# A change to a kernel

A Trainium2 kernel in raw Bass for eight cores. Each change is traced through the code before it is run; then its result is given, and at the end why.

## The inputs

From the reference program:

~~~python
D_MODEL = 2048
BATCH = 4
SEQ = 4096
DEPTH = 1
CONV_WIDTH = D_MODEL // 2
CONV_KERNEL = 31
ATTN_WIDTH = D_MODEL - CONV_WIDTH
N_HEADS = 16
HEAD_DIM = ATTN_WIDTH // N_HEADS
MIX_WIDTH = CONV_WIDTH + ATTN_WIDTH
DILATED_PATTERNS = ((128, 1), (512, 4), (2048, 16))
SPLITS = (CONV_WIDTH, CONV_WIDTH, CONV_WIDTH, ATTN_WIDTH, ATTN_WIDTH, ATTN_WIDTH, ATTN_WIDTH)
IN_WIDTH = sum(SPLITS)
SPLIT_POINTS = tuple(int(i) for i in np.cumsum(SPLITS)[:-1])
RMS_EPS = 1e-6
LN_EPS = 1e-5
MASK_VALUE = -1e30
def setup_inputs(seed: int = 0) -> dict:
    key = jax.random.key(seed)
    ks = jax.random.split(key, 13)
    f32 = jnp.float32
    nrm = lambda k, shape, scale: jax.random.normal(k, shape, f32) * scale
    return {
        "x": nrm(ks[0], (BATCH, SEQ, D_MODEL), 1.0),
        "norm_g": 1.0 + nrm(ks[1], (DEPTH, D_MODEL), 0.02),
        "w_in": nrm(ks[2], (DEPTH, D_MODEL, IN_WIDTH), D_MODEL ** -0.5),
        "conv_w": nrm(ks[3], (DEPTH, CONV_KERNEL, CONV_WIDTH), CONV_KERNEL ** -0.5),
        "conv_b": nrm(ks[4], (DEPTH, CONV_WIDTH), 0.01),
        "conv_norm_g": 1.0 + nrm(ks[5], (DEPTH, CONV_WIDTH), 0.02),
        "conv_norm_b": nrm(ks[6], (DEPTH, CONV_WIDTH), 0.01),
        "conv_pw_w": nrm(ks[7], (DEPTH, CONV_WIDTH, CONV_WIDTH), CONV_WIDTH ** -0.5),
        "conv_pw_b": nrm(ks[8], (DEPTH, CONV_WIDTH), 0.01),
        "q_norm_g": 1.0 + nrm(ks[9], (DEPTH, HEAD_DIM), 0.02),
        "k_norm_g": 1.0 + nrm(ks[10], (DEPTH, HEAD_DIM), 0.02),
        "w_out": nrm(ks[11], (DEPTH, MIX_WIDTH, D_MODEL), MIX_WIDTH ** -0.5),
    }
~~~

## The kernel

This version passes the check below. Parts that the changes do not touch are left out, as marked.

~~~python
import numpy as np
import ml_dtypes
from contextlib import ExitStack
import concourse.bass as bass
import concourse.mybir as mybir
from concourse.bass_utils import run_bass_kernel_spmd
F32 = mybir.dt.float32
BF16 = mybir.dt.bfloat16
ALU = mybir.AluOpType
AF = mybir.ActivationFunctionType
D = 2048
S = 4096
NB = 4
TPC = 2048
TB = 1024
IN_W = 7168
COL = dict(val=0, glu=1024, gate=2048, q=3072, k=4096, v=5120, bg=6144)
RMS_EPS = 1e-6
LN_EPS = 1e-5
SB_BASE = 16512
SB_END = 229344
NVT = 45
def by_place(ap):
    return ap.rearrange("p (r j) -> p r j", r=16)
def in_time(ap):
    return ap.rearrange("p (r j) -> p j r", r=16)
def by_time(ap):
    return ap.rearrange("p (j r) -> p r j", r=16)
def sl(start, count, step=1):
    return slice(start, start + (count - 1) * step + 1, step)
class Signal:
    def __init__(self, sem, step, known):
        self.sem, self.step, self.known = sem, step, known
        self.n, self.values = 0, {}
    def tick(self, *key):
        self.n += self.step
        self.values[key] = self.n
        return self.sem, self.step
    def at(self, *key):
        return self.sem, self.known.get(key, 1)
    def now(self):
        return self.sem, self.n
class Signals:
    def __init__(self, nc, es, known):
        self.nc, self.es, self.known, self.all = nc, es, known, {}
    def make(self, name, step=1):
        s = Signal(self.es.enter_context(self.nc.semaphore(name)), step, self.known.get(name, {}))
        self.all[name] = s
        return s
    def table(self):
        return {n: s.values for n, s in self.all.items()}
class Psum:
    def __init__(self, sg, known):
        self.full_sem = [sg.make(f"psum_full{u}").sem for u in range(12)]
        self.free_sem = [sg.make(f"psum_free{u}").sem for u in range(12)]
        self.before, self.place, self.known = [None] * 8, {}, known
        self.uses = [0] * 12
    def take(self, key, unit):
        banks = (unit,) if unit < 8 else (2 * unit - 16, 2 * unit - 15)
        held = {self.before[b] for b in banks if self.before[b]}
        self.uses[unit] += 1
        self.place[key] = (unit, self.uses[unit])
        for b in banks:
            self.before[b] = self.place[key]
        return [(self.free_sem[u], n) for u, n in sorted(held)]
    def unit(self, key):
        return (self.place.get(key) or self.known[key])[0]
    def filled(self, key):
        return self.full_sem[self.unit(key)], 1
    def freed(self, key):
        return self.free_sem[self.unit(key)], 1
    def full(self, key):
        unit, n = self.known.get(key, (8, 1))
        return self.full_sem[unit], n
    def done(self, key):
        unit, n = self.known.get(key, (8, 1))
        return self.free_sem[unit], n
class Mem:
    def __init__(self, nc):
        self.nc, self.n = nc, 0
    def at(self, name, shape, dt, off):
        self.n += 1
        size = int(np.prod(shape[1:])) * (2 if dt == BF16 else 4)
        end = off + (size + 31) // 32 * 32
        assert end <= SB_END, (name, end)
        return self.nc.alloc_sbuf_tensor_at(f"{name}_{self.n}", list(shape), dt, offset=off), end
def build_once(known, known_units):
    nc = bass.Bass("TRN2", target_bir_lowering=False)
    dt_in = lambda name, shape, dt=F32: nc.dram_tensor(name, list(shape), dt, kind="ExternalInput").ap()
# ... lines 90 to 93 left out
    vecq_d = dt_in("vecq", [128, 3, 32])
    pwb_d = dt_in("pwb", [128, 8])
    qkg_d = dt_in("qkg", [128, 2])
    pw_d = dt_in("pw", [1024, 1024])
    w_out = dt_in("w_out", [D, D])
    flag_d = dt_in("flag", [128, 1])
# ... lines 100 to 104 left out
    out_d = nc.dram_tensor("out", [TPC, D], F32, kind="ExternalOutput").ap()
    kT_s = nc.dram_tensor("kT_s", [8, 128, 2 * TPC], BF16, kind="Internal").ap()
    v_s = nc.dram_tensor("v_s", [8, 2, 256, 8, 132], BF16, kind="Internal").ap()
    h_s = nc.dram_tensor("h_s", [128, 16, TB], BF16, kind="Internal").ap()
    u_s = nc.dram_tensor("u_s", [2, 4, 32, 4, 264], BF16, kind="Internal").ap()
    sw_s = nc.dram_tensor("sw_s", [2, 4, 32, 4, 256], BF16, kind="Internal").ap()
    d_s = nc.dram_tensor("d_s", [4, 1, TB], F32, kind="Internal").ap()
    es = ExitStack()
    sg = Signals(nc, es, known)
    P = Psum(sg, known_units)
    mem = Mem(nc)
    pos = SB_BASE
    def keep(name, shape, dt):
        nonlocal pos
        t, pos = mem.at(name, shape, dt, pos)
        return t
# ... lines 121 to 126 left out
    mixT = keep("mixT", [128, 16, TB], BF16)
    ident = keep("ident", [128, 128], BF16)
    onesbd = keep("onesbd", [128, 128], BF16)
    onesq = keep("onesq", [128, 128], BF16)
    identq = keep("identq", [128, 32], BF16)
    taps = keep("taps", [128, 8, 144], BF16)
    vecq = keep("vecq", [128, 3, 32], F32)
    vec05 = keep("vec05", [128, 2, 32], F32)
    vec025 = keep("vec025", [128, 2, 32], F32)
    pwb05 = keep("pwb05", [128, 8], F32)
    qkg = keep("qkg", [128, 2], F32)
    flag = keep("flag", [128, 1], F32)
    u_tail = keep("u_tail", [128, 8, 4, 8], BF16)
    arena = pos
    wkv3 = mem.at("wkv3", [128, 16, 512], BF16, SB_END - 16384)[0]
    htail = mem.at("htail", [128, 16, 32], BF16, SB_END - 16384 - 1024)[0]
    wkv = wbuf + [wkv3]
    masks = mem.at("masks", [128, 4, 1024], BF16, SB_END - 8192)[0]
    def region(specs, start):
        out, p = {}, start
        for name, count, shape, dt in specs:
            ts = []
            for i in range(count):
                t, p = mem.at(name + (str(i) if count > 1 else ""), shape, dt, p)
                ts.append(t)
            out[name] = ts if count > 1 else ts[0]
        return out, p
    NORM_SPEC = [("xt", 3, [128, D], F32), ("xn", 2, [128, D], BF16), ("gbt", 1, [128, D], F32), ("ss", 2, [128, 1], F32),
                 ("rs", 2, [128, 1], F32)]
    KV_SPEC = [("vnat", 1, [128, 8, 8, 2, 66], BF16), ("ksq", 2, [128, TB], BF16), ("kln", 2, [128, TB], F32),
               ("kTo", 2, [128, TB], BF16)]
    kvb, p0 = region(KV_SPEC, arena)
    nb, p1 = region(NORM_SPEC, p0)
    assert p1 <= SB_END - 16384 - 1024
    cvy, py = region([("y", 1, [128, 32, 256], F32)], arena)
    y = cvy["y"]
    gth, pe_ = mem.at("gth", [128, TB], F32, py)
    cvb, pc = region([("ybf", 2, [128, 4, 256], BF16), ("ysq", 2, [128, 4, 256], BF16), ("th", 1, [128, TB], F32),
                      ("ubf", 2, [128, 4, 264], BF16), ("us", 2, [128, 4, 264], BF16), ("wt", 2, [128, 144, 32], BF16)], pe_)
    lnb, pl = region([("th2", 2, [128, 4, 256], F32), ("vp", 2, [128, 4, 256], F32), ("mean", 1, [128, 256], F32),
                      ("tmp", 1, [128, 256], F32), ("rstd", 1, [128, 256], F32), ("swb", 2, [128, 4, 256], BF16),
                      ("swT", 1, [128, 8, TB], BF16)], pe_)
    qb, pq = region([("qsq", 2, [128, TB], BF16), ("qln", 1, [128, TB], F32)], pl)
    assert max(pc, pq) <= SB_END - 8192
    atb, pa = region([("bth", 1, [128, TB], F32), ("inv", 1, [128, TB], F32), ("den", 2, [128, 2, 8], F32),
                      ("rden", 2, [128, 2, 8], F32)], arena)
    otb, _ = region([("xr", 6, [128, 512], F32), ("ot", 4, [128, 512], F32)], pa)
    atb2, pa = region([("kTw", 2, [128, 3 * TB], BF16), ("vt", 2, [128, NVT, 132], BF16), ("pt", 6, [128, 1024], BF16),
# ... lines 175 to 177 left out
    PP = [nc.alloc_psum_tensor(f"PP{i}", [128, 1024], F32) for i in range(4)]
    PPb = [t.bitcast(BF16) for t in PP]
    def bank(b):
        return PP[b // 2][:, (b % 2) * 512:(b % 2) * 512 + 512]
    def bank_bf(b):
        return PPb[b // 2][:, (b % 2) * 1024:(b % 2) * 1024 + 1024].rearrange("p (c t) -> p c t", c=8)
    def pair(key):
        return PP[P.unit(key) - 8]
    ident_in = sg.make("ident_in", 16)
    consts_in = sg.make("consts_in", 16)
    vec05_made = sg.make("vec05_made")
    masks_in = sg.make("masks_in", 16)
    kv_w_in = [sg.make(f"kv_w_in{i}", 16) for i in range(4)]
    w_in_slot = [sg.make(f"w_in{i}", 16) for i in range(3)]
    x_in = [sg.make(f"x_in{i}", 16) for i in range(3)]
    gb_in = sg.make("gb_in", 16)
    s0_ss = sg.make("s0_ss")
# ... lines 195 to 202 left out
    h_stored = sg.make("h_stored", 16)
# ... lines 204 to 213 left out
    stat_added = sg.make("stat_added")
    var_made = sg.make("var_made")
    rstd_ln = sg.make("rstd_ln")
    rstd_made = sg.make("rstd_made")
    y_centred = sg.make("y_centred")
    y_scaled = sg.make("y_scaled")
    th2_made = sg.make("th2_made")
    vp_made = sg.make("vp_made")
    sw_stored = sg.make("sw_stored", 16)
    sw_in = sg.make("sw_in", 16)
    swish_made = sg.make("swish_made")
    gth_made = sg.make("gth_made")
    k_in = [sg.make(f"k_in{i}", 16) for i in range(2)]
    vt_in = [sg.make(f"vt_in{i}", 16) for i in range(2)]
    qsq_made = sg.make("qsq_made")
    qexp_made = sg.make("qexp_made")
    gate_tanh = sg.make("gate_tanh")
    mask_made = sg.make("mask_made")
# ... lines 232 to 248 left out
    def weight(stage, blk, kind, i=0):
        n = order[stage, blk, kind, i]
        return (wpw if kind == "pw" else wbuf)[n % 3], w_in_slot[n % 3].at(n), n
    ORDER = (0, 1, 3, 2)
    HOF = {0: hTB, 1: hTA, 3: hTB, 2: hTA}
# ... lines 254 to 266 left out
    def norm_act(e):
        for it in range(34):
            if it >= 2:
                n = it - 2
                blk, tt = ORDER[n // 8], n % 8
                if n in (16, 24):
                    e.wait_ge(*P.full(("k", ORDER[n // 8 - 2], 7)))
                if n == 24:
                    e.wait_ge(*htail_made.at())
                key = ("tr", n, 0)
                e.wait_ge(*P.full(key))
                e.copy(out=HOF[blk][:, 0:8, tt * 128:tt * 128 + 128], in_=bank_bf(P.unit(key))).then_inc(*P.freed(key))
            if it < 32:
                i = it % 2
                e.wait_ge(*x_in[it % 3].at(it))
                if it >= 2:
                    e.wait_ge(*P.full(("tr", it - 2, 1)))
                e.activation(out=nb["xn"][i][:], in_=nb["xt"][it % 3][:], func=AF.Square,
                             accum_out=nb["ss"][i][:]).then_inc(*s0_ss.tick(it))
                e.wait_ge(*s0_ss.now())
                e.activation(out=nb["rs"][i][:], in_=nb["ss"][i][:], func=AF.Ln, bias=RMS_EPS,
                             scale=1.0 / D).then_inc(*s0_ln.tick(it))
                e.wait_ge(*s0_ln.now())
                e.activation(out=nb["rs"][i][:], in_=nb["rs"][i][:], func=AF.Exp, scale=-0.5).then_inc(*s0_rs.tick(it))
            yield
    def norm_dve(e):
        e.wait_ge(*gb_in.at())
        for it in range(34):
            if it >= 2:
# ... lines 296 to 302 left out
                e.wait_ge(*P.full(key))
                e.tensor_copy(out=HOF[blk][:, 8:16, tt * 128:tt * 128 + 128], in_=bank_bf(P.unit(key))).then_inc(*P.freed(key))
            if 1 <= it <= 32:
                n = it - 1
                e.wait_ge(*s0_rs.at(n))
                e.scalar_tensor_tensor(out=nb["xn"][n % 2][:], in0=nb["xt"][n % 3][:], scalar=nb["rs"][n % 2][:],
                                       in1=nb["gbt"][:], op0=ALU.mult, op1=ALU.mult).then_inc(*s0_xn.tick(n))
            yield
    def norm_pe(e):
# ... lines 312 to 325 left out
    def norm_steps(bg, i, slot):
        if slot % 2 if 0 < i < 3 else i == 0 and slot % 2 == 0:
            next(bg, None)
    def first_steps(bg, cb, tt):
        if tt < 7 if cb == 0 else tt % 2:
            next(bg, None)
    def v_order(i):
        return [(cb, tt) for cb in range(2) for tt in range(8)] if i == 0 else [(cb, tt) for tt in range(8) for cb in range(2)]
    def kv_pe(e, i, bg):
        blk = ORDER[i]
        H = HOF[blk]
# ... lines 337 to 339 left out
        for n, (cb, tt) in enumerate(v_order(i)):
            e.wait_ge(*P.done(("tr", 8 * i + tt, 0)))
            e.wait_ge(*P.done(("tr", 8 * i + tt, 1)))
            if i == 0 and tt == 0:
                e.wait_ge(*kv_w_in[cb].at())
# ... lines 345 to 355 left out
        def proj(hp, half):
            key = ("k", blk, hp)
            if half == 0:
                if i == 0 and hp % 4 == 0:
                    e.wait_ge(*kv_w_in[2 + hp // 4].at())
                for s in P.take(key, 8 + hp % 2):
                    e.wait_ge(*s)
            for c in range(16):
                m = e.matmul(pair(key)[:, half * 512:half * 512 + 512], lhsT=wkv[2 + hp // 4][:, c, (hp % 4) * 128:(hp % 4) * 128 + 128],
                             rhs=H[:, c, half * 512:half * 512 + 512], start=(c == 0), stop=(c == 15))
            if half == 1:
                m.then_inc(*P.filled(key))
# ... lines 368 to 385 left out
    def kv_act(e, i, bg):
        blk = ORDER[i]
        if i == 0:
            for _ in range(3):
                next(bg)
        for cb, tt in v_order(i):
            if i == 0:
                first_steps(bg, cb, tt)
            elif cb == 0:
                norm_steps(bg, i, tt)
            if cb == 0:
                if tt == 0 and i:
                    e.wait_ge(*v_stored.at(ORDER[i - 1]))
                key = ("v", blk, 0, tt)
                e.wait_ge(*P.full(key))
                e.copy(out=kvb["vnat"][:, 0:4, tt, :, 0:64],
                       in_=bank(P.unit(key)).rearrange("p (g h e) -> p g h e", h=2, e=64)).then_inc(*P.freed(key))
        for hp in range(8):
            key, kn, j = ("k", blk, hp), ("kn", blk, hp), hp % 2
            e.wait_ge(*P.full(key))
            if hp >= 2:
                e.wait_ge(*P.full(("kn", blk, hp - 2)))
            e.activation(out=kvb["ksq"][j][:], in_=pair(key)[:], func=AF.Square).then_inc(*ksq_made.tick(blk, hp))
            norm_steps(bg, i, 8 + hp)
            e.wait_ge(*P.full(kn))
            if hp >= 2:
                e.wait_ge(*P.done(("k", blk, hp - 2)))
            elif i:
                e.wait_ge(*P.done(("k", ORDER[i - 1], hp + 6)))
            e.activation(out=kvb["kln"][j][:].rearrange("p (j r) -> p j r", r=16), in_=in_time(pair(kn)[:]), func=AF.Ln,
                         bias=RMS_EPS, scale=1.0 / 64).then_inc(*P.freed(kn))
            e.wait_ge(*P.done(kn))
            e.activation(out=kvb["kln"][j][:], in_=kvb["kln"][j][:], func=AF.Exp, scale=-0.5).then_inc(*kexp_made.tick(blk, hp))
    def kv_dve(e, i, bg):
        blk = ORDER[i]
        vnat = kvb["vnat"]
        ones_v = vnat[:].rearrange("p g t h e -> p (g t h) e")[:, :, 64:66]
        if i == 0:
            for _ in range(3):
                next(bg)
        for cb, tt in v_order(i):
            if i == 0:
                first_steps(bg, cb, tt)
            elif cb == 0:
                norm_steps(bg, i, tt)
            if cb == 1:
                if tt == 0 and i:
                    e.wait_ge(*v_stored.at(ORDER[i - 1]))
                if tt == 0 and i in (0, 2):
                    e.memset(ones_v, 1.0).then_inc(*(ones_set.tick(2) if i else ones_set.tick(0, 0)))
                if tt == 0 and i == 0:
                    e.wait_ge(*consts_in.at())
                    e.wait_ge(*ones_set.now())
                    e.tensor_scalar(out=ones_v, in0=ones_v, scalar1=flag[:, 0:1], scalar2=None,
                                    op0=ALU.mult).then_inc(*ones_set.tick(0))
                key = ("v", blk, 1, tt)
                e.wait_ge(*P.full(key))
                e.tensor_copy(out=vnat[:, 4:8, tt, :, 0:64],
                              in_=bank(P.unit(key)).rearrange("p (g h e) -> p g h e", h=2, e=64)).then_inc(*P.freed(key))
        for hp in range(8):
            key, j = ("k", blk, hp), hp % 2
            norm_steps(bg, i, 8 + hp)
            e.wait_ge(*kexp_made.at(blk, hp))
            if hp >= 2:
                e.wait_ge(*k_stored[j].at(blk, hp - 2))
            elif i:
                e.wait_ge(*k_stored[j].at(ORDER[i - 1], hp + 6))
            e.scalar_tensor_tensor(out=kvb["kTo"][j][:].rearrange("p (j r) -> p j r", r=16), in0=in_time(pair(key)[:]),
                                   scalar=qkg[:, 1:2], in1=kvb["kln"][j][:].rearrange("p (j r) -> p j r", r=16),
                                   op0=ALU.mult, op1=ALU.mult).then_inc(*P.freed(key))
        if i == 1:
            for q in range(4):
                m = e.tensor_copy(out=htail[:, :, 8 * q:8 * q + 8].rearrange("p c (j s) -> p c j s", s=4),
                                  in_=hTA[:].rearrange("p c (s q j) -> p q c j s", q=4, j=64)[:, q, :, 62:64])
            m.then_inc(*htail_made.tick())
    def kv_sp(e, i, bg):
        blk = ORDER[i]
# ... lines 463 to 465 left out
        for cb, tt in v_order(i):
# ... lines 467 to 470 left out
            if i == 2 and cb == 0:
                for half in range(2):
                    e.wait_ge(*P.done(("tr", 23, half)))
                e.dma_start(out=h_s[:, 2 * tt:2 * tt + 2], in_=hTB[:, 2 * tt:2 * tt + 2]
                            ).then_inc(*(h_stored.tick() if tt == 7 else h_stored.tick(tt)))
        e.wait_ge(*ones_set.at(i // 2 * 2))
        for cb, tt in v_order(i):
            e.wait_ge(*P.done(("v", blk, cb, tt)))
        for h in range(2):
            e.dma_start(out=v_s[:, h, blk * 64:blk * 64 + 64].rearrange("g j t e -> j g (t e)"),
                        in_=kvb["vnat"][64 * h:64 * h + 64].rearrange("p g t h e -> p g (t h e)")
                        ).then_inc(*(v_stored.tick(blk) if h else v_stored.tick(blk, 0)))
        for hp in range(8):
            norm_steps(bg, i, 8 + hp)
            e.wait_ge(*P.done(("k", blk, hp)))
            e.dma_start(out=kT_s[hp, :, blk * TB:(blk + 1) * TB],
                        in_=kvb["kTo"][hp % 2][:]).then_inc(*k_stored[hp % 2].tick(blk, hp))
    def of_phase(ap, q):
        return ap.rearrange("p (s q j) -> p q j s", q=4, j=64)[:, q]
    def by_steps(ap):
        return ap.rearrange("p (j s) -> p s j", s=4)
    def conv_pe(e, blk):
        def proj(kind, c, u):
            wb, w_ok, n = weight("conv", blk, kind, c // 4)
            e.wait_ge(*w_ok)
            key = (kind, blk, c)
            for s in P.take(key, u):
                e.wait_ge(*s)
            for half in range(2):
                for ck in range(16):
                    m = e.matmul(pair(key)[:, half * 512:half * 512 + 512], lhsT=wb[:, ck, (c % 4) * 128:(c % 4) * 128 + 128],
                                 rhs=hTA[:, ck, half * 512:half * 512 + 512], start=(ck == 0), stop=(ck == 15))
            m.then_inc(*P.filled(key))
            w_last[n] = key
        def halo(wi):
            for kind, name, b in (("hv", "val", 4), ("hg", "glu", 5)):
                wb, w_ok, n = weight("conv", blk, name, wi)
                e.wait_ge(*w_ok)
                key = (kind, wi)
                for s in P.take(key, b):
                    e.wait_ge(*s)
                for j in range(4):
                    for ck in range(16):
                        m = e.matmul(bank(b)[:, 32 * j:32 * j + 32], lhsT=wb[:, ck, j * 128:(j + 1) * 128],
                                     rhs=htail[:, ck, :], start=(ck == 0), stop=(ck == 15))
                m.then_inc(*P.filled(key))
        def conv(c):
            key = ("cv", blk, c)
            for s in P.take(key, 10):
                e.wait_ge(*s)
            e.wait_ge(*u_in[c % 2].at(blk, c))
            e.wait_ge(*wt_made.at(blk, c))
            wt = cvb["wt"][c % 2][:].rearrange("k (x p) c -> k x (p c)", p=4)
            for g in range(4):
                for d in range(9):
                    m = e.matmul(pair(key)[:, 256 * g:256 * g + 256], lhsT=wt[:, 9 * g + d, :],
                                 rhs=cvb["us"][c % 2][:, g, 8 - d:264 - d], start=(d == 0), stop=(d == 8))
            m.then_inc(*P.filled(key))
        def stats(c):
            for kind, tile, ok, b in (("S", "ybf", ybf_made, 6), ("Q", "ysq", ysq_made, 7)):
# ... lines 531 to 567 left out
        for co in range(8):
# ... lines 569 to 577 left out
    def conv_act(e, blk):
        if blk == 2:
            e.wait_ge(*v_stored.at(2))
            e.wait_ge(*k_stored[0].at(2, 6))
            e.wait_ge(*k_stored[1].at(2, 7))
        else:
            e.wait_ge(*mixb_made.at(2, 7, 1))
        def squares(c):
            e.wait_ge(*P.done(("cv", blk, c)))
            if c >= 2:
                e.wait_ge(*stat_added.at(blk, c - 2))
            e.copy(out=cvb["ybf"][c % 2][:], in_=y[:, 4 * c:4 * c + 4, :]).then_inc(*ybf_made.tick(blk, c))
            e.activation(out=cvb["ysq"][c % 2][:], in_=y[:, 4 * c:4 * c + 4, :], func=AF.Square).then_inc(*ysq_made.tick(blk, c))
        def gate(c):
            e.wait_ge(*P.full(("gate", blk, c)))
            if c:
                e.wait_ge(*P.done(("gate", blk, c - 1)))
            e.activation(out=gth[:], in_=pair(("gate", blk, c))[:], func=AF.Tanh, scale=0.5).then_inc(*gth_made.tick(blk, c))
        for c in range(8):
            if c:
                e.wait_ge(*u_made.at(blk, c - 1))
            if blk == 2 and c % 4 == 0:
                wi = c // 4
                e.wait_ge(*P.full(("hg", wi)))
                e.activation(out=cvb["th"][:, 0:128], in_=bank(5)[:, 0:128], func=AF.Tanh, scale=0.5).then_inc(*P.freed(("hg", wi)))
                e.wait_ge(*P.done(("hv", wi)))
            e.wait_ge(*P.full(("glu", blk, c)))
            e.activation(out=cvb["th"][:], in_=pair(("glu", blk, c))[:], func=AF.Tanh,
                         scale=0.5).then_inc(*P.freed(("glu", blk, c)))
            if c:
                squares(c - 1)
        gate(0)
        gate(1)
        squares(7)
        gate(2)
        e.wait_ge(*P.done(("Q", blk)))
        e.activation(out=lnb["rstd"][:], in_=lnb["tmp"][:], func=AF.Ln, bias=LN_EPS).then_inc(*rstd_ln.tick(blk))
        e.wait_ge(*rstd_ln.now())
        e.activation(out=lnb["rstd"][:], in_=lnb["rstd"][:], func=AF.Exp, scale=-0.5).then_inc(*rstd_made.tick(blk))
        for c in range(8):
            i = c % 2
            if c >= 2:
                e.wait_ge(*swish_made.at(blk, c - 2))
            e.wait_ge(*y_scaled.at(blk, c))
            for g in range(4):
                n = 4 * c + g
                m = e.activation(out=lnb["th2"][i][:, g, :], in_=y[:, n, :], func=AF.Tanh, scale=vec05[:, 0, n:n + 1],
                                 bias=vec05[:, 1, n:n + 1])
            m.then_inc(*th2_made.tick(blk, c))
            for g in range(4):
                n = 4 * c + g
                m = e.activation(out=lnb["vp"][i][:, g, :], in_=y[:, n, :], func=AF.Identity, scale=vec025[:, 0, n:n + 1],
                                 bias=vec025[:, 1, n:n + 1])
            m.then_inc(*vp_made.tick(blk, c))
            if c < 5:
                gate(3 + c)
    def conv_dve(e, blk):
        if blk == 2:
            e.wait_ge(*v_stored.at(2))
            e.wait_ge(*k_stored[0].at(2, 6))
            e.wait_ge(*k_stored[1].at(2, 7))
        def tap_weights(c):
            if c >= 2:
                e.wait_ge(*P.full(("cv", blk, c - 2)))
            e.tensor_tensor(out=cvb["wt"][c % 2][:], in0=identq[:].unsqueeze(1).to_broadcast([128, 144, 32]),
                            in1=taps[:, c, :].unsqueeze(2).to_broadcast([128, 144, 32]), op=ALU.mult).then_inc(*wt_made.tick(blk, c))
        def taken(c):
            e.wait_ge(*P.full(("cv", blk, c)))
            e.tensor_tensor(out=y[:, 4 * c:4 * c + 4, :], in0=pair(("cv", blk, c))[:].rearrange("p (g j) -> p g j", g=4),
                            in1=vecq[:, 0, 4 * c:4 * c + 4].unsqueeze(2).to_broadcast([128, 4, 256]),
                            op=ALU.add).then_inc(*P.freed(("cv", blk, c)))
        if blk == 2:
            e.wait_ge(*taps_made.at())
        tap_weights(0)
        tap_weights(1)
        def gated(c):
            e.wait_ge(*gth_made.at(blk, c))
            e.scalar_tensor_tensor(out=mixT[:, c, :], in0=gth[:], scalar=1.0, in1=pair(("gate", blk, c))[:],
                                   op0=ALU.add, op1=ALU.mult).then_inc(*P.freed(("gate", blk, c)))
        for c in range(8):
            ub = cvb["ubf"][c % 2]
            if blk == 2 and c % 4 == 0:
                wi = c // 4
                e.wait_ge(*P.done(("hg", wi)))
                e.wait_ge(*P.full(("hv", wi)))
                e.scalar_tensor_tensor(out=u_tail[:, c:c + 4].rearrange("p c q i -> p (c q i)"), in0=cvb["th"][:, 0:128],
                                       scalar=1.0, in1=bank(4)[:, 0:128], op0=ALU.add, op1=ALU.mult).then_inc(*P.freed(("hv", wi)))
            if c >= 2:
                e.wait_ge(*u_stored.at(blk, c - 2))
            elif blk == 3:
                e.wait_ge(*u_stored.at(2, c + 6))
            if blk == 2:
                e.wait_ge(*P.done(("hv", c // 4)))
            else:
                e.wait_ge(*u_made.at(2, c))
            e.tensor_copy(out=ub[:, :, 0:8], in_=u_tail[:, c])
            e.wait_ge(*P.done(("glu", blk, c)))
            for q in range(4):
                m = e.scalar_tensor_tensor(out=ub[:, q, 8:264].rearrange("p (j s) -> p j s", s=4), in0=of_phase(cvb["th"][:], q),
                                           scalar=1.0, in1=of_phase(pair(("val", blk, c))[:], q), op0=ALU.add, op1=ALU.mult)
                if q == 2:
                    m.then_inc(*u_made.tick(blk, c, 0))
            m.then_inc(*P.freed(("val", blk, c)))
            e.wait_ge(*P.done(("val", blk, c)))
            e.tensor_copy(out=u_tail[:, c], in_=ub[:, :, 256:264]).then_inc(*u_made.tick(blk, c))
            if c == 1 and blk == 3:
                for n in range(4):
                    e.wait_ge(*ot_out[n].at(2, 28 + n))
            if c:
                taken(c - 1)
            if 1 <= c < 7:
                tap_weights(c + 1)
        if blk == 2:
            e.wait_ge(*h_stored.at())
        gated(0)
        gated(1)
        taken(7)
        gated(2)
        mean, rstd, tmp = lnb["mean"], lnb["rstd"], lnb["tmp"]
        e.wait_ge(*P.full(("S", blk)))
        e.wait_ge(*P.full(("Q", blk)))
        e.tensor_scalar(out=mean[:], in0=bank(6)[:, 0:256], scalar1=1.0 / 1024, scalar2=None,
                        op0=ALU.mult).then_inc(*P.freed(("S", blk)))
        e.wait_ge(*P.done(("S", blk)))
        e.tensor_tensor(out=tmp[:], in0=mean[:], in1=mean[:], op=ALU.mult).then_inc(*var_made.tick(blk))
        e.wait_ge(*var_made.now())
        e.scalar_tensor_tensor(out=tmp[:], in0=bank(7)[:, 0:256], scalar=1.0 / 1024, in1=tmp[:], op0=ALU.mult,
                               op1=ALU.subtract).then_inc(*P.freed(("Q", blk)))
        def each(ap):
            return ap[:].unsqueeze(1).to_broadcast([128, 4, 256])
        def scaled(c):
            yc = y[:, 4 * c:4 * c + 4, :]
            e.tensor_tensor(out=yc, in0=yc, in1=each(mean), op=ALU.subtract).then_inc(*y_centred.tick(blk, c))
            e.wait_ge(*y_centred.now())
            if c == 0:
                e.wait_ge(*rstd_made.at(blk))
            e.tensor_tensor(out=yc, in0=yc, in1=each(rstd), op=ALU.mult).then_inc(*y_scaled.tick(blk, c))
        scaled(0)
        for c in range(8):
            i = c % 2
            if c < 7:
                scaled(c + 1)
            e.wait_ge(*vp_made.at(blk, c))
            e.wait_ge(*th2_made.at(blk, c))
            if c >= 2:
                e.wait_ge(*sw_stored.at(blk, c - 2))
            e.scalar_tensor_tensor(out=lnb["swb"][i][:], in0=lnb["th2"][i][:], scalar=1.0, in1=lnb["vp"][i][:], op0=ALU.add,
                                   op1=ALU.mult).then_inc(*swish_made.tick(blk, c))
            if c < 5:
                gated(3 + c)
    def pw_dve(e, blk):
        for c in range(8):
            e.wait_ge(*P.done(("gate", blk, c)))
        for co in range(8):
            key = ("pw", blk, co)
            e.wait_ge(*P.full(key))
            for q in range(4):
                out = mixT[:, co, :].rearrange("p (s q j) -> p q s j", q=4, j=64)[:, q]
                m = e.scalar_tensor_tensor(out=out, in0=by_steps(pair(key)[:, 256 * q:256 * q + 256]), scalar=pwb05[:, co:co + 1],
                                           in1=out, op0=ALU.add, op1=ALU.mult)
            m.then_inc(*P.freed(key))
    def conv_sp(e, blk):
        for c in range(8):
            us = cvb["us"][c % 2]
            e.wait_ge(*u_made.at(blk, c))
            if c >= 2:
                e.wait_ge(*u_in[c % 2].at(blk, c - 2))
            elif blk == 3:
                e.wait_ge(*u_in[c % 2].at(2, c + 6))
            e.dma_start(out=u_s[c % 2].rearrange("g c q j -> (g c) q j"), in_=cvb["ubf"][c % 2][:]).then_inc(*u_stored.tick(blk, c))
            e.wait_ge(*u_stored.now())
            if c >= 2:
                e.wait_ge(*P.full(("cv", blk, c - 2)))
            for q in range(4):
                e.dma_start(out=us[32 * q:32 * q + 32], in_=u_s[c % 2, :, :, q, :].rearrange("g c j -> c g j")
                            ).then_inc(*(u_in[c % 2].tick(blk, c) if q == 3 else u_in[c % 2].tick(blk, c, q)))
        for c in range(8):
            e.wait_ge(*swish_made.at(blk, c))
            if c >= 2:
                e.wait_ge(*sw_in.at(blk, c - 2))
            elif blk == 3:
                e.wait_ge(*sw_in.at(2, c + 6))
            e.dma_start(out=sw_s[c % 2].rearrange("q c g j -> (q c) g j"), in_=lnb["swb"][c % 2][:]).then_inc(*sw_stored.tick(blk, c))
            e.wait_ge(*sw_stored.now())
            for g in range(4):
                e.dma_start(out=lnb["swT"][32 * g:32 * g + 32, c, :].rearrange("p (q j) -> p q j", q=4),
                            in_=sw_s[c % 2, :, :, g, :].rearrange("q c j -> c q j")
                            ).then_inc(*(sw_in.tick(blk, c) if g == 3 else sw_in.tick(blk, c, g)))
# ... lines 766 to 794 left out
    def q_act(e, blk, hp):
        key, qn, i = ("q", blk, hp), ("qn", blk, hp), hp % 2
        e.wait_ge(*P.full(key))
        if hp >= 2:
            e.wait_ge(*P.full(("qn", blk, hp - 2)))
        e.activation(out=qb["qsq"][i][:], in_=pair(key)[:], func=AF.Square).then_inc(*qsq_made.tick(blk, hp))
        e.wait_ge(*P.full(qn))
        if hp:
            e.wait_ge(*P.done(("q", blk, hp - 1)))
        e.activation(out=qb["qln"][:], in_=pair(qn)[:], func=AF.Ln, bias=RMS_EPS, scale=1.0 / 64).then_inc(*P.freed(qn))
        e.wait_ge(*P.done(qn))
        e.activation(out=qb["qln"][:], in_=qb["qln"][:], func=AF.Exp, scale=-0.5).then_inc(*qexp_made.tick(blk, hp))
    def q_dve(e, blk, hp):
        key = ("q", blk, hp)
        e.wait_ge(*qexp_made.at(blk, hp))
        e.scalar_tensor_tensor(out=mixT[:, 8 + hp, :], in0=pair(key)[:], scalar=qkg[:, 0:1], in1=qb["qln"][:],
                               op0=ALU.mult, op1=ALU.mult).then_inc(*P.freed(key))
    NSTEP = 48
    LAG = 2
    def step_of(k):
        return k // 6, k % 6 // 3, (2, 1, 0)[k % 3]
    def queries(ap, c):
        return ap.rearrange("p (s c v j) -> p c s v j", s=4, c=2, v=2)[:, c]
    def sums(ap):
        return ap.rearrange("p (s v j) -> p s v j", s=4, v=2)
# ... lines 820 to 834 left out
    def attn_pe(e, blk):
        def scores(k):
# ... lines 837 to 842 left out
            if k == 0:
                e.wait_ge(*P.done(("q", blk, 6)))
                e.wait_ge(*P.done(("q", blk, 7)))
            last = [None, None]
            for at in units(c, pat):
# ... lines 848 to 873 left out
        def gate(k):
            hp, part = k // 6, k % 6
            half = part // 3
            wb, w_ok, n = weight("attn", blk, "bg", hp // 4)
            key = ("bg", blk, hp, half)
            if part % 3 == 0:
                e.wait_ge(*w_ok)
                for s in P.take(key, 6 + half):
                    e.wait_ge(*s)
            for c in ((0, 1, 2, 3, 4, 5), (6, 7, 8, 9, 10), (11, 12, 13, 14, 15))[part % 3]:
                m = e.matmul(bank(6 + half), lhsT=wb[:, c, (hp % 4) * 128:(hp % 4) * 128 + 128],
                             rhs=hTA[:, c, half * 512:half * 512 + 512], start=(c == 0), stop=(c == 15))
            if part % 3 == 2:
                m.then_inc(*P.filled(key))
                w_last[n] = key
# ... lines 889 to 894 left out
    def acc_of(hp, h):
        return atb["acc"][hp % 2 * 2 + h]
    def half_of(ap, c):
        return ap.rearrange("p (s c x) -> p c s x", s=4, c=2)[:, c]
# ... lines 899 to 967 left out
    def attn_sp(e, blk):
        e0 = blk * TB
        lo = e0 - 2 * TB
        def load_k(hp):
            e.dma_start(out=atb["kTw"][hp % 2][:], in_=kT_s[hp, :, lo:e0 + TB]).then_inc(*k_in[hp % 2].tick(blk, hp))
        def rows_of(hp, first, count):
            return v_s[hp].rearrange("h j t e -> h (j t) e")[:, first // 2:(first + count) // 2, :]
        def load_v16(hp):
            vt, sig = atb["vt"][hp % 2], vt_in[hp % 2]
            e.dma_start(out=vt[:, 21:37].rearrange("p (h t) e -> p h (t e)", h=2),
                        in_=rows_of(hp, lo, 2 * TB).rearrange("h (p t) e -> p h (t e)", t=8)).then_inc(*sig.tick(blk, hp, 5))
            e.dma_start(out=vt[:, 37:45].rearrange("p (h t) e -> p h (t e)", h=2),
                        in_=rows_of(hp, e0, TB).rearrange("h (p t) e -> p h (t e)", t=4)).then_inc(*sig.tick(blk, hp, 6))
        def load_v4(hp):
            vt, sig = atb["vt"][hp % 2], vt_in[hp % 2]
            for h in range(2):
                e.dma_start(out=vt[:, 9:21].rearrange("p (m h t) e -> p h m (t e)", m=3, h=2)[:, h],
                            in_=rows_of(hp, e0 - 512, 1536)[h].rearrange("(m p t) e -> p m (t e)", m=3, t=2)
                            ).then_inc(*sig.tick(blk, hp, 1 + h))
        def load_v1(hp):
            vt, sig = atb["vt"][hp % 2], vt_in[hp % 2]
            for h in range(2):
                e.dma_start(out=vt[sl(h, 64, 2), 0:9], in_=rows_of(hp, e0 - 128, 1152)[h].rearrange("(t p) e -> p t e", p=64)
                            ).then_inc(*(sig.tick(blk, hp) if h else sig.tick(blk, hp, 0)))
        e.wait_ge(*swish_made.at(blk, 7))
        if blk == 2:
            e.dma_start(out=masks[:], in_=masks_d).then_inc(*masks_in.tick())
# ... lines 995 to 1003 left out
        for hp in range(8):
# ... lines 1005 to 1015 left out
            for h in range(2):
                e.wait_ge(*P.done(("o", blk, hp, h, 1)))
                row = 64 - h
                e.dma_start(out=atb["den"][i][:, h, :], in_=acc_of(hp, h)[row:row + 1, :].rearrange("o (p x) -> o p x", x=8)
# ... lines 1020 to 1025 left out
            if hp:
                e.wait_ge(*mixb_made.at(blk, hp - 1, 1))
            e.wait_ge(*den_out.now())
            for h in range(2):
                e.dma_start(out=atb["inv"][64 * h:64 * h + 64, :], in_=d_s[2 * i + h].partition_broadcast(64)
# ... lines 1031 to 1055 left out
    def out_dve(e, blk):
        for n in range(32):
            key = ("out", blk, n)
            e.wait_ge(*xr_in[n % 6].at(blk, n))
            if n >= 4:
                e.wait_ge(*ot_out[n % 4].at(blk, n - 4))
            e.wait_ge(*P.full(key))
            e.tensor_tensor(out=otb["ot"][n % 4][:], in0=bank(n % 6), in1=otb["xr"][n % 6][:],
                            op=ALU.add).then_inc(*P.freed(key))
    def out_act(e, blk):
        for n in range(32):
            e.wait_ge(*P.done(("out", blk, n)))
            for h in range(2):
                rows = sl((blk - 2) * TB + 2 * (n % 8) + h, 64, 16)
                key = (blk, n) if h else (blk, n, 0)
                e.dma_start(out=out_d[rows, n // 8 * 512:n // 8 * 512 + 512],
                            in_=otb["ot"][n % 4][64 * h:64 * h + 64, :]).then_inc(*ot_out[n % 4].tick(*key))
    def out_sp(e, blk):
        for h in range(2):
            e.wait_ge(*P.full(("s", blk, 47, h)))
        for n in range(32):
            if n >= 6:
                e.wait_ge(*P.done(("out", blk, n - 6)))
            for h in range(2):
                rows = sl(blk * TB + 2 * (n % 8) + h, 64, 16)
# ... lines 1081 to 1089 left out
    with es, nc.Block() as block:
        @block.tensor
        def _(e):
            e.wait_ge(*ident_in.at())
            norm = norm_pe(e)
            for i in range(4):
                kv_pe(e, i, norm)
            for blk in (2, 3):
                conv_pe(e, blk)
                q_pe(e, blk)
                pw_pe(e, blk)
                attn_pe(e, blk)
                out_pe(e, blk)
        @block.scalar
        def _(e):
            e.dma_start(out=ident[:], in_=ident_d).then_inc(*ident_in.tick())
            for n, (dst, src) in enumerate(((onesbd, onesbd_d), (onesq, onesq_d), (identq, identq_d),
                                            (vecq, vecq_d), (pwb05, pwb_d), (qkg, qkg_d), (flag, flag_d))):
                e.dma_start(out=dst[:], in_=src).then_inc(*(consts_in.tick() if n == 6 else consts_in.tick(n)))
            norm = norm_act(e)
            for i in range(4):
                kv_act(e, i, norm)
            e.wait_ge(*vec05_made.at())
            for blk in (2, 3):
                conv_act(e, blk)
                for hp in range(8):
                    q_act(e, blk, hp)
                attn_act(e, blk)
                out_act(e, blk)
        @block.vector
        def _(e):
            norm = norm_dve(e)
            for i in range(4):
                kv_dve(e, i, norm)
                if i == 0:
                    e.wait_ge(*consts_in.at())
                    e.tensor_scalar(out=pwb05[:], in0=pwb05[:], scalar1=0.5, scalar2=None, op0=ALU.mult).then_inc(*vec05_made.tick(0))
                    e.tensor_scalar(out=vec025[:], in0=vecq[:, 1:3, :], scalar1=0.25, scalar2=None, op0=ALU.mult).then_inc(*vec05_made.tick(1))
                    e.tensor_scalar(out=vec05[:], in0=vecq[:, 1:3, :], scalar1=0.5, scalar2=None, op0=ALU.mult).then_inc(*vec05_made.tick())
                    e.wait_ge(*vec05_made.now())
                    e.wait_ge(*taps_in.at())
                    e.tensor_scalar(out=taps[:], in0=taps[:], scalar1=0.5, scalar2=None, op0=ALU.mult).then_inc(*taps_made.tick())
            for blk in (2, 3):
                conv_dve(e, blk)
                for hp in range(8):
                    q_dve(e, blk, hp)
                pw_dve(e, blk)
                attn_dve(e, blk)
                out_dve(e, blk)
        @block.gpsimd
        def _(e):
            for n, kind in enumerate(("v", "v", "k", "k")):
                if n:
                    e.wait_ge(*x_in[2 * n % 3].at(2 * n))
                first = COL[kind] + n % 2 * 512
                e.dma_start(out=wkv[n][:], in_=w_in[:, first:first + 512].rearrange("(c p) n -> p c n", p=128)
                            ).then_inc(*kv_w_in[n].tick())
            e.dma_start(out=taps[:], in_=taps_d).then_inc(*taps_in.tick())
            for n, (stage, blk, kind, i) in enumerate(loads):
                if n < 2:
                    e.wait_ge(*P.full(("v", 2, n, 7)))
                elif n == 2:
                    e.wait_ge(*P.full(("k", 2, 3)))
                else:
                    e.wait_ge(*P.full(w_last[n - 3]))
                if kind == "pw":
                    dst, src = wpw[n % 3], pw_d
                elif kind == "out":
                    dst, src = wbuf[n % 3], w_out[:, i * 512:i * 512 + 512]
                else:
                    dst, src = wbuf[n % 3], w_in[:, COL[kind] + i * 512:COL[kind] + i * 512 + 512]
                e.dma_start(out=dst[:], in_=src.rearrange("(c p) n -> p c n", p=128)).then_inc(*w_in_slot[n % 3].tick(n))
        @block.sync
        def _(e):
            norm = norm_sp(e)
            next(norm)
            for i in range(4):
                kv_sp(e, i, norm)
            for blk in (2, 3):
                conv_sp(e, blk)
                attn_sp(e, blk)
                out_sp(e, blk)
            for n in range(4):
                e.wait_ge(*ot_out[n].at(2, 28 + n))
                e.wait_ge(*ot_out[n].at(3, 28 + n))
    return nc, sg.table(), P.place
def build_program():
    _, known, units = build_once({}, {})
    return build_once(known, units)[0]
def _masks():
# ... lines 1180 to 1194 left out
    for c in range(2):
        places = np.array([4 * (u // 2) + 2 * c + u % 2 for u in range(8)])
        r8, j8 = np.repeat(places, 8)[None, :], np.tile(np.arange(8), 8)[None, :]
        r16, j16 = np.repeat(places, 16)[None, :], np.tile(np.arange(16), 8)[None, :]
# ... lines 1199 to 1203 left out
def _taps(w):
    a = np.zeros((4, 32, 8, 4, 9, 4), np.float32)
    wg = w.reshape(31, 8, 4, 32)
    for q in range(4):
        for d in range(9):
            for p in range(4):
                k = 30 - (4 * d + p - q)
                if 0 <= k <= 30:
                    a[q, :, :, :, d, p] = wg[k].transpose(2, 0, 1)
    return np.ascontiguousarray(a.reshape(128, 8, 144))
def _consts():
    bf = ml_dtypes.bfloat16
    onesbd = np.zeros((128, 128), np.float32)
    onesbd[:64, :64] = 1
    onesbd[64:, 64:] = 1
    return dict(masks=_masks().astype(bf), ident=np.eye(128, dtype=np.float32).astype(bf),
                onesbd=onesbd.astype(bf), onesq=np.kron(np.eye(4, dtype=np.float32), np.ones((32, 32), np.float32)).astype(bf),
                identq=np.tile(np.eye(32, dtype=np.float32), (4, 1)).astype(bf))
def kernel(x, norm_g, w_in, conv_w, conv_b, conv_norm_g, conv_norm_b, conv_pw_w, conv_pw_b,
# ... lines 1223 to 1225 left out
    cq = lambda v: np.tile(f(v)[0].reshape(32, 32).T, (4, 1))
    cm = lambda v: np.ascontiguousarray(f(v)[0].reshape(8, 128).T)
    shared = dict(
# ... lines 1229 to 1231 left out
        vecq=np.ascontiguousarray(np.stack([cq(conv_b), cq(conv_norm_g), cq(conv_norm_b)], axis=1)),
        pwb=cm(conv_pw_b),
        qkg=np.ascontiguousarray(np.stack([np.tile(f(q_norm_g)[0], 2), np.tile(f(k_norm_g)[0], 2)], axis=1)),
# ... lines 1235 to 1255 left out
~~~

## The check

Each version is built for the chip and then run in the instruction-level simulator with its race detector on. The run must end, and the outputs must be finite and agree with the reference within bounds. A version can fail by a data race, a semaphore race, a deadlock, NaN or inf, wrong values, a read of memory that it has not written, or a refusal by the build. The simulator fills memory that was never written with NaN and refuses most reads of bytes that still belong to an earlier tile.

## Change 1, to the kernel above

~~~diff
--- before.py
+++ after.py
@@ -131,9 +131,7 @@
     identq = keep("identq", [128, 32], BF16)
     taps = keep("taps", [128, 8, 144], BF16)
     vecq = keep("vecq", [128, 3, 32], F32)
-    vec05 = keep("vec05", [128, 2, 32], F32)
-    vec025 = keep("vec025", [128, 2, 32], F32)
-    pwb05 = keep("pwb05", [128, 8], F32)
+    pwb = keep("pwb", [128, 8], F32)
     qkg = keep("qkg", [128, 2], F32)
     flag = keep("flag", [128, 1], F32)
     u_tail = keep("u_tail", [128, 8, 4, 8], BF16)
@@ -160,12 +158,11 @@
     assert p1 <= SB_END - 16384 - 1024
     cvy, py = region([("y", 1, [128, 32, 256], F32)], arena)
     y = cvy["y"]
-    gth, pe_ = mem.at("gth", [128, TB], F32, py)
     cvb, pc = region([("ybf", 2, [128, 4, 256], BF16), ("ysq", 2, [128, 4, 256], BF16), ("th", 1, [128, TB], F32),
-                      ("ubf", 2, [128, 4, 264], BF16), ("us", 2, [128, 4, 264], BF16), ("wt", 2, [128, 144, 32], BF16)], pe_)
-    lnb, pl = region([("th2", 2, [128, 4, 256], F32), ("vp", 2, [128, 4, 256], F32), ("mean", 1, [128, 256], F32),
+                      ("ubf", 2, [128, 4, 264], BF16), ("us", 2, [128, 4, 264], BF16), ("wt", 2, [128, 144, 32], BF16)], py)
+    lnb, pl = region([("mean", 1, [128, 256], F32),
                       ("tmp", 1, [128, 256], F32), ("rstd", 1, [128, 256], F32), ("swb", 2, [128, 4, 256], BF16),
-                      ("swT", 1, [128, 8, TB], BF16)], pe_)
+                      ("swT", 1, [128, 8, TB], BF16)], py)
     qb, pq = region([("qsq", 2, [128, TB], BF16), ("qln", 1, [128, TB], F32)], pl)
     assert max(pc, pq) <= SB_END - 8192
     atb, pa = region([("bth", 1, [128, TB], F32), ("inv", 1, [128, TB], F32), ("den", 2, [128, 2, 8], F32),
@@ -185,7 +182,6 @@
         return PP[P.unit(key) - 8]
     ident_in = sg.make("ident_in", 16)
     consts_in = sg.make("consts_in", 16)
-    vec05_made = sg.make("vec05_made")
     masks_in = sg.make("masks_in", 16)
     kv_w_in = [sg.make(f"kv_w_in{i}", 16) for i in range(4)]
     w_in_slot = [sg.make(f"w_in{i}", 16) for i in range(3)]
@@ -217,12 +213,9 @@
     rstd_made = sg.make("rstd_made")
     y_centred = sg.make("y_centred")
     y_scaled = sg.make("y_scaled")
-    th2_made = sg.make("th2_made")
-    vp_made = sg.make("vp_made")
     sw_stored = sg.make("sw_stored", 16)
     sw_in = sg.make("sw_in", 16)
     swish_made = sg.make("swish_made")
-    gth_made = sg.make("gth_made")
     k_in = [sg.make(f"k_in{i}", 16) for i in range(2)]
     vt_in = [sg.make(f"vt_in{i}", 16) for i in range(2)]
     qsq_made = sg.make("qsq_made")
@@ -590,9 +583,7 @@
             e.activation(out=cvb["ysq"][c % 2][:], in_=y[:, 4 * c:4 * c + 4, :], func=AF.Square).then_inc(*ysq_made.tick(blk, c))
         def gate(c):
             e.wait_ge(*P.full(("gate", blk, c)))
-            if c:
-                e.wait_ge(*P.done(("gate", blk, c - 1)))
-            e.activation(out=gth[:], in_=pair(("gate", blk, c))[:], func=AF.Tanh, scale=0.5).then_inc(*gth_made.tick(blk, c))
+            e.activation(out=mixT[:, c, :], in_=pair(("gate", blk, c))[:], func=AF.Silu).then_inc(*P.freed(("gate", blk, c)))
         for c in range(8):
             if c:
                 e.wait_ge(*u_made.at(blk, c - 1))
@@ -606,6 +597,8 @@
                          scale=0.5).then_inc(*P.freed(("glu", blk, c)))
             if c:
                 squares(c - 1)
+        if blk == 2:
+            e.wait_ge(*h_stored.at())
         gate(0)
         gate(1)
         squares(7)
@@ -617,18 +610,13 @@
         for c in range(8):
             i = c % 2
             if c >= 2:
-                e.wait_ge(*swish_made.at(blk, c - 2))
+                e.wait_ge(*sw_stored.at(blk, c - 2))
             e.wait_ge(*y_scaled.at(blk, c))
             for g in range(4):
                 n = 4 * c + g
-                m = e.activation(out=lnb["th2"][i][:, g, :], in_=y[:, n, :], func=AF.Tanh, scale=vec05[:, 0, n:n + 1],
-                                 bias=vec05[:, 1, n:n + 1])
-            m.then_inc(*th2_made.tick(blk, c))
-            for g in range(4):
-                n = 4 * c + g
-                m = e.activation(out=lnb["vp"][i][:, g, :], in_=y[:, n, :], func=AF.Identity, scale=vec025[:, 0, n:n + 1],
-                                 bias=vec025[:, 1, n:n + 1])
-            m.then_inc(*vp_made.tick(blk, c))
+                m = e.activation(out=lnb["swb"][i][:, g, :], in_=y[:, n, :], func=AF.Silu, scale=vecq[:, 1, n:n + 1],
+                                 bias=vecq[:, 2, n:n + 1])
+            m.then_inc(*swish_made.tick(blk, c))
             if c < 5:
                 gate(3 + c)
     def conv_dve(e, blk):
@@ -650,10 +638,6 @@
             e.wait_ge(*taps_made.at())
         tap_weights(0)
         tap_weights(1)
-        def gated(c):
-            e.wait_ge(*gth_made.at(blk, c))
-            e.scalar_tensor_tensor(out=mixT[:, c, :], in0=gth[:], scalar=1.0, in1=pair(("gate", blk, c))[:],
-                                   op0=ALU.add, op1=ALU.mult).then_inc(*P.freed(("gate", blk, c)))
         for c in range(8):
             ub = cvb["ubf"][c % 2]
             if blk == 2 and c % 4 == 0:
@@ -687,12 +671,7 @@
                 taken(c - 1)
             if 1 <= c < 7:
                 tap_weights(c + 1)
-        if blk == 2:
-            e.wait_ge(*h_stored.at())
-        gated(0)
-        gated(1)
         taken(7)
-        gated(2)
         mean, rstd, tmp = lnb["mean"], lnb["rstd"], lnb["tmp"]
         e.wait_ge(*P.full(("S", blk)))
         e.wait_ge(*P.full(("Q", blk)))
@@ -712,19 +691,8 @@
             if c == 0:
                 e.wait_ge(*rstd_made.at(blk))
             e.tensor_tensor(out=yc, in0=yc, in1=each(rstd), op=ALU.mult).then_inc(*y_scaled.tick(blk, c))
-        scaled(0)
         for c in range(8):
-            i = c % 2
-            if c < 7:
-                scaled(c + 1)
-            e.wait_ge(*vp_made.at(blk, c))
-            e.wait_ge(*th2_made.at(blk, c))
-            if c >= 2:
-                e.wait_ge(*sw_stored.at(blk, c - 2))
-            e.scalar_tensor_tensor(out=lnb["swb"][i][:], in0=lnb["th2"][i][:], scalar=1.0, in1=lnb["vp"][i][:], op0=ALU.add,
-                                   op1=ALU.mult).then_inc(*swish_made.tick(blk, c))
-            if c < 5:
-                gated(3 + c)
+            scaled(c)
     def pw_dve(e, blk):
         for c in range(8):
             e.wait_ge(*P.done(("gate", blk, c)))
@@ -733,7 +701,7 @@
             e.wait_ge(*P.full(key))
             for q in range(4):
                 out = mixT[:, co, :].rearrange("p (s q j) -> p q s j", q=4, j=64)[:, q]
-                m = e.scalar_tensor_tensor(out=out, in0=by_steps(pair(key)[:, 256 * q:256 * q + 256]), scalar=pwb05[:, co:co + 1],
+                m = e.scalar_tensor_tensor(out=out, in0=by_steps(pair(key)[:, 256 * q:256 * q + 256]), scalar=pwb[:, co:co + 1],
                                            in1=out, op0=ALU.add, op1=ALU.mult)
             m.then_inc(*P.freed(key))
     def conv_sp(e, blk):
@@ -1104,12 +1072,12 @@
         def _(e):
             e.dma_start(out=ident[:], in_=ident_d).then_inc(*ident_in.tick())
             for n, (dst, src) in enumerate(((onesbd, onesbd_d), (onesq, onesq_d), (identq, identq_d),
-                                            (vecq, vecq_d), (pwb05, pwb_d), (qkg, qkg_d), (flag, flag_d))):
+                                            (vecq, vecq_d), (pwb, pwb_d), (qkg, qkg_d), (flag, flag_d))):
                 e.dma_start(out=dst[:], in_=src).then_inc(*(consts_in.tick() if n == 6 else consts_in.tick(n)))
             norm = norm_act(e)
             for i in range(4):
                 kv_act(e, i, norm)
-            e.wait_ge(*vec05_made.at())
+            e.wait_ge(*consts_in.at())
             for blk in (2, 3):
                 conv_act(e, blk)
                 for hp in range(8):
@@ -1123,10 +1091,6 @@
                 kv_dve(e, i, norm)
                 if i == 0:
                     e.wait_ge(*consts_in.at())
-                    e.tensor_scalar(out=pwb05[:], in0=pwb05[:], scalar1=0.5, scalar2=None, op0=ALU.mult).then_inc(*vec05_made.tick(0))
-                    e.tensor_scalar(out=vec025[:], in0=vecq[:, 1:3, :], scalar1=0.25, scalar2=None, op0=ALU.mult).then_inc(*vec05_made.tick(1))
-                    e.tensor_scalar(out=vec05[:], in0=vecq[:, 1:3, :], scalar1=0.5, scalar2=None, op0=ALU.mult).then_inc(*vec05_made.tick())
-                    e.wait_ge(*vec05_made.now())
                     e.wait_ge(*taps_in.at())
                     e.tensor_scalar(out=taps[:], in0=taps[:], scalar1=0.5, scalar2=None, op0=ALU.mult).then_inc(*taps_made.tick())
             for blk in (2, 3):
~~~

### Trace

1. The diff, hunk by hunk.
- Constants: `vec05`, `vec025` go; `pwb05` becomes `pwb` [128,8] F32.
- Regions: `gth` goes; `cvb` and `lnb` both start at `py`; `th2` and `vp` go.
- Signals `vec05_made`, `th2_made`, `vp_made`, `gth_made` go.
- `conv_act`: `gate` writes `mixT[:, c, :]` by Silu and frees the gate pair; a wait on `h_stored` is added; one Silu writes `swb`, ticking `swish_made`, after a wait on `sw_stored`.
- `conv_dve`: `gated` and the swish product go; `scaled(c)` runs eight times.
- `pw_dve` uses `pwb`; setup loads `pwb`, ACT waits on `consts_in`, three scalings go.

2. Is the arithmetic the same? Old gate: g(1+tanh(g/2)) = 2·silu(g). Old swish: (tanh(z/2)+1)·z/4 = silu(z)/2. Old product: (pw/2 + b/2)·2·silu(g). New: (pw + b)·silu(g). They are equal. The halved taps remain, matching the unchanged `1 + tanh` in `u`. `vecq` stacks conv_b, norm_g, norm_b, so indices 1 and 2 are scale and bias.

3. Who writes `pwb` and `vecq` before use? Seven DMAs tick `consts_in` to 112, and `consts_in.tick()` at n == 6 gives key () that total. ACT waits on it before `conv_act`; DVE keeps its wait at i == 0. Both reads are covered.

4. Are the operands legal? Silu is in the Trainium skill's ScalarE function list, with per-partition scale and bias. Gate reads PSUM and writes bf16 to SBUF; swish is SBUF to SBUF. ScalarE may do both.

5. `mixT` on ACT. For blk 2, `e.wait_ge(*h_stored.at())` precedes gate(0), as it preceded `gated(0)` on DVE. For blk 3, earlier readers are the blk 2 output matmuls; `out_act` has waited on `P.done(("out", 2, n))` for all 32, each following its matmul. `pw_dve` waits on `P.done(("gate", blk, c))` for every c before modifying in place. Ordered.

6. Can the new order lock? ACT runs gate(0), gate(1), squares(7). squares(7) needs `P.done(("cv", blk, 7))`, from DVE `taken(7)`, which no longer waits for gates. DVE then needs S and Q, which follow squares(7). scaled(0) needs `rstd_made`, from ACT after `P.done(("Q", blk))`. For c = 2, ACT waits on `sw_stored(0)`, which SP issues after `swish_made(0)`; c = 7 waits on `sw_stored(5)`. SP's waits on `sw_in(c-2)` are on its own DMAs. No cycle shows. `conv_pe` is partly left out, but its gate frees now come earlier from ACT under the same semaphore.

7. Byte offsets relative to py.
- `ybf` 0–4096, `ysq` 4096–8192, `th` 8192–12288, `ubf` 12288–16512, `us` 16512–20736, `wt` 20736–39168.
- `mean` 0, `tmp` 1024, `rstd` 2048–3072, `swb` 3072–7168, `swT` 7168–23552; then `qsq` to 27648, `qln` to 31744.
Does `mean` hit a live `ybf`? DVE waits for both S and Q full before writing it; the printed names make those the finished sums. `rstd` follows Q done. `swb[0]` follows `y_scaled(0)`, later still.

8. Does `swT` hit live conv buffers? Its first DMA follows `swish_made(0)`, hence Q, hence squares(7), hence `taken(7)`, which waited for cv 7 full. The conv reads of `us` and `wt` are done by then. `ubf` was stored before `us` was loaded, and `th` was last read before `P.done(("val", blk, 7))`. This closes.

9. The attention buffers share the arena. `bth` and `inv` take 8192 bytes, `den` and `rden` 256: pa = arena + 8448. `kTw` is 2 × 6144: 8448–20736. `vt` is 45·132·2 = 11880, padded to 11904: `vt[0]` 20736–32640, `vt[1]` 32640–44544. `pt` is 6 × 2048: 44544–56832. `y` is 32768 bytes, so py = arena + 32768. Relative to py: `vt[1]` is −128 to 11776, `pt` 11776 to 24064.

10. What did they meet before? `gth` 0–4096, `th2` 4096–12288, `vp` 12288–20480, `mean`, `tmp`, `rstd` to 23552, `swb` 23552–27648, `swT` 27648–44032. So `vt[1]` lay on `gth` and `th2` only, both dead once `swish_made(blk, 7)` is reached: exactly the wait printed at the head of `attn_sp`. `swT`, which lives until the pw matmuls end, lay clear of `kTw`, `vt` and `pt`.

11. Now `vt[1]` covers `swT` from 7168 to 11776: channels c = 0, 1 and 512 bytes of c = 2. Is that memory dead when `vt[1]` is loaded? Readers of `swT` are the pw matmuls, which PE issues after `conv_pe` and `q_pe`. SP runs `conv_sp`, then `attn_sp`, whose only printed wait before the loads is `e.wait_ge(*swish_made.at(blk, 7))`. That says nothing of pw, and nothing printed on SP waits for `sw_in(blk, 7)` or `P.full(("pw", ...))`. DMA order is no help: the Trainium skill says two DMAs through one engine are not ordered except by the completion semaphore.

12. When is hp = 1 loaded? Lines 995–1003 and 1005–1015 are left out, so the exact place and waits of those loads cannot be seen. The double buffer `hp % 2` and the printed wait on `("o", blk, hp, h, 1)` after lines 1005–1015 fit a prefetch of head 1 before head 0 ends. A wait there that follows a score matmul would order it after pw, since matmuls complete in program order; none is printed. The overlap is real, the early load possible and not proved.

13. `pt` over `swT`: ACT writes `pt` from scores, and scores come after `pw_pe` on PE, so pw reads are over. `kTw` and `vt[0]` lie inside `y` (end 32640 < 32768). The last `y` read is ACT's Silu for c = 7, whose completion is `swish_made(blk, 7)`; earlier ACT work is FIFO. These close.

14. blk 3 entry: `tap_weights(0)` writes `wt` after `out_dve` of blk 2, whose `P.full(("out", ...))` waits follow all attention matmuls; `otb` ends at arena + 28928, inside `y`, and `taken(0)` follows the `ot_out` waits. Closed.

15. Weighing: arithmetic, signals and the gate move hold. The one serious finding is `swT` moved under `vt[1]`, where the only printed guard for the loads is `swish_made(blk, 7)`, sufficient for the old tenants and not for the new one. A prefetch of head 1 would overwrite channels that pw has yet to read, unordered with both the `sw_in` writes and the matmul reads. The forecast is a data race, with doubt because the load lines are left out.

Verdict before the run: it fails with a data race (chance of passing: 36 in 100).

### Result

The version failed with a data race.

~~~text
RaceCondition: Single-core race (core 0)
READ(swT_57_99) without proper synchronization with prior op WRITE(vt1_80_122) that updates vt_in1 to 16, but this READ only waited on vt_in1 >= 0. The prior op is SDMA packets on HWDGE queue of SP (qSPDynamicHW) engines 0,1,2,3,4,5,6,7,8,9,10,11,12,13,14,15 (#202 on engine 0).
Prior Instruction I-16401 :  SP DMACopy out=[dt.bfloat16@vt1_80_122_set+2772:[[5940, 128], [1056, 2], [1, 1056]]] in=[dt.bfloat16@v_s_set+540672:[[1056, 128], [270336, 2], [1, 1056]]] queue=qSPDynamicHW mode=Copy oob_is_err=True cce_op=AluOpType.bypass single_packet=False ant_dge_precooked=True  update:S[vt_in1]+=16
Current Instruction I-4940 :  PE Matmult out=[dt.float32@PP2_set:[[1024, 128], [1, 512]]] in=[dt.bfloat16@swT_57_99_set:[[8192, 128], [1, 512]], dt.bfloat16@wbufpw2_6_48_set:[[8192, 128], [1, 128]]] start_tensor_calc=True stop_tensor_calc=False tile_size=(128, 128) tile_position=(0, 0) 
~~~

## Trying a fix

Step 11 found this: the WRITE into `vt1` at element 2772 is `load_v16`, slots 21 to 36, bytes 5416 to 9640 past `py`, crossing `swT` from 7168. The pw matmul reading `swT` waited only for `vt_in1 >= 0`, so that load needs disjoint bytes.

~~~diff
--- before.py
+++ after.py
@@ -163,5 +163,5 @@
     lnb, pl = region([("mean", 1, [128, 256], F32),
                       ("tmp", 1, [128, 256], F32), ("rstd", 1, [128, 256], F32), ("swb", 2, [128, 4, 256], BF16),
-                      ("swT", 1, [128, 8, TB], BF16)], py)
+                      ("swT", 1, [128, 8, TB], BF16)], py + 20480)
     qb, pq = region([("qsq", 2, [128, TB], BF16), ("qln", 1, [128, TB], F32)], pl)
     assert max(pc, pq) <= SB_END - 8192
~~~

`swT` returns to 27648 to 44032 past `py`, clear of `vt[1]`, which ends at 11776; `qsq` and `qln` also regain their old places. The end, 52224 past `py`, is that of the passing version, whose arena lay higher. The fused Silu and direct gate remain. `vt[1]` now meets only finished conv buffers. The remaining risk is a later fault that the first race hid, such as wrong values or a left-out use of shared bytes. Chance of passing: 88 in 100.

The patched version passed the check.

The run confirms that moving `swT` removes the reported race; the patched version was not run on a chip. The patch cures the fault without a new wait and gives up compact placement: the layout of `lnb` skips 20480 bytes before `mean`. The cause's "needs disjoint bytes" is too strong, as a wait on the pw reads would also order the load. The offsets assume a left-out `atb2` start.

## Why change 1 failed

The deciding rule is the race report's: a write and a read of the same bytes need an order between them. SP's printed guard, `e.wait_ge(*swish_made.at(blk, 7))`, does not cover PE's pw reads.

Before the change, by the visible layout, `swT` began at py + 27648, above the end of `vt[1]`. The earlier tenants of the bytes of `vt[1]` were finished by that wait. A chip is harmed too (not run): with no such order, V rows can replace the pw input.

The trace in hindsight. The forecast was right. Step 11 decided it, and step 13 holds for `pt`. Step 10 has a false detail, "`vt[1]` lay on `gth` and `th2` only": by step 9's own −128 it also covered the last 128 bytes of `y` and, since `cvb` too began at `pe_`, `ybf` and most of `ysq`; that wait likewise covers the last reads of all three. Step 15's "unordered with both the `sw_in` writes and the matmul reads" is half false: SP's waits on `sw_in.at(blk, c - 2)` in `conv_sp` reach channel 5, and `vt[1]` reaches only channels 0 to 2, so only the matmul reads are unordered. Step 12 rested on left-out lines, and step 9 on an `atb2` start that is not printed. The failing run settles step 12's doubt: the head 1 load is not ordered after the pw matmul. The reported DMA reaches channel 0 and 424 bytes of channel 1; step 11's wider range is that of the whole `vt[1]`. In the patched version `pt` still covers `mean`, `tmp`, `rstd` and the first 512 bytes of `swb`, but follows pw through the scores.

To carry over. When removed scratch buffers let later ones slide down in a hand-placed arena, recompute which next-phase tiles now cover each moved buffer, and check that the first write of each such tile is ordered after the moved buffer's last use, and not only after the old tenant's.
